# A change to a kernel

A Trainium2 kernel in Tile. Each change is traced through the code before it is run; then its result is given, and at the end why.

## The inputs

From the reference program:

~~~python
D_MODEL = 1024
BATCH = 1
SEQ = 1024
DEPTH = 1
GRID_W = 64
CTX_LEN = 256
DA_HEAD_DIM = 64
DA_V_DIM = 2 * DA_HEAD_DIM
DA_WIDTH = D_MODEL // 2
DA_HEADS = DA_WIDTH // DA_V_DIM
QK_COLS = DA_HEADS * DA_HEAD_DIM
SG_CHUNK = 128
SG_GROUP_DIM = 128
SG_WIDTH = D_MODEL - DA_WIDTH
SG_GROUPS = SG_WIDTH // SG_GROUP_DIM
MIX_WIDTH = DA_WIDTH + SG_WIDTH
KV_LO = 2 * QK_COLS
KV_HI = 4 * QK_COLS + DA_WIDTH
IN_COLS = KV_HI + 2 * SG_WIDTH
Q_BLOCK = 128
ROPE_THETA = 10000.0
MOE_GROUPS = 4
MOE_EXPERTS_PER_GROUP = 8
N_EXPERTS = MOE_GROUPS * MOE_EXPERTS_PER_GROUP
MOE_TOP_K = 2
D_EXPERT = D_MODEL
MOE_BLOCK = 128
EPS = 1e-5
DEEPNORM_ALPHA = (2.0 * DEPTH) ** 0.25
DEEPNORM_BETA = (8.0 * DEPTH) ** -0.25
kernel_name = 'hybrid_diffattn_sgmlp_hmoe_dit_block'
~~~

The reference program's inputs, by name, type and shape:

~~~text
x: float32 [1, 1024, 1024]
c: float32 [1, 1024]
ctx: float32 [1, 256, 1024]
c_ctx: float32 [1024]
w_mod: float32 [1, 1024, 6144]
b_mod: float32 [1, 6144]
w_in: float32 [1, 1024, 2560]
lam_q1: float32 [1, 64]
lam_k1: float32 [1, 64]
lam_q2: float32 [1, 64]
lam_k2: float32 [1, 64]
subln_g: float32 [1, 128]
sg_ln_g: float32 [1, 512]
sg_ln_b: float32 [1, 512]
sg_w: float32 [1, 4, 128, 128]
sg_b: float32 [1, 4, 128]
w_out: float32 [1, 1024, 1024]
ln1_g: float32 [1, 1024]
ln1_b: float32 [1, 1024]
router_group_w: float32 [1, 1024, 4]
router_group_b: float32 [1, 4]
router_expert_w: float32 [1, 1024, 32]
router_expert_b: float32 [1, 32]
exp_w_gate: float32 [1, 32, 1024, 1024]
exp_w_up: float32 [1, 32, 1024, 1024]
exp_w_down: float32 [1, 32, 1024, 1024]
ln2_g: float32 [1, 1024]
ln2_b: float32 [1, 1024]
~~~

## The kernel

This version passes the check below. Parts that the changes do not touch are left out, as marked.

~~~python
import math
from contextlib import ExitStack
import numpy as np
import concourse.bass as bass
import concourse.tile as tile
from concourse import mybir
from concourse._compat import with_exitstack
F32 = mybir.dt.float32
F32R = mybir.dt.float32r
BF = mybir.dt.bfloat16
I32 = mybir.dt.int32
U32 = mybir.dt.uint32
AF = mybir.ActivationFunctionType
OP = mybir.AluOpType
AX = mybir.AxisListType
P = 128
D = 1024
KT = D // P
L = 1024
LC = 256
LK = L + LC
NT = L // P
NKT = LK // P
H = 4
NE = 32
NG = 4
EPG = 8
TCUT = 832
WB = 4, 9, 9
LA, LB = 3, 2
TCUT6 = 512
NGP = 8
EPS = 1e-5
ALPHA = 2.0 ** 0.25
# ... lines 35 to 40 stand in the diff
def hybrid_block_kernel(ctx, tc, x, c, cx, c_ctx, w_mod, b_mod, w_in, lam_q1, lam_k1, lam_q2,
                        lam_k2, subln_g, sg_ln_g, sg_ln_b, sg_w, sg_b, w_out, ln1_g, ln1_b,
                        rg_w, rg_b, re_w, re_b, ew_gate, ew_up, ew_down, ln2_g, ln2_b,
                        rope_cos, rope_sin, out, dbg=None):
    nc = tc.nc
    SB = lambda st, name, side=None: st.enter_context(
        tc.tile_pool(name=name, bufs=1, reuse_waits="tile", **({"side": side} if side else {})))
    PS = lambda st, name, side=None: st.enter_context(
        tc.tile_pool(name=name, bufs=1, reuse_waits="tile", space=bass.MemoryType.PSUM,
                     **({"side": side} if side else {})))
    dram = ctx.enter_context(tc.tile_pool(name="dram", bufs=1, space=bass.MemoryType.DRAM))
    sg_d = dram.tile([4, P, L], F32, name="sg_d")
    v_d = dram.tile([NKT, P, HALF], F32, name="v_d")
    const = SB(ctx, "const")
    ident = const.tile([P, P], F32, name="ident")
    ones = const.tile([P, P], F32, name="ones")
    lam_s = const.tile([P, 2], F32, name="lam_s")
    nlam = const.tile([P, 1], F32, name="nlam")
    eps_t = const.tile([P, 1], F32, name="eps")
    jp = const.tile([P, P], I32, name="jp")
    nc.gpsimd.iota(jp, pattern=[[1, P]], base=0, channel_multiplier=-1)
    nc.vector.tensor_scalar(ident, jp, 0.0, None, op0=OP.is_equal)
    nc.vector.memset(ones, 1.0)
    nc.vector.memset(eps_t, EPS)
    gemm = ExitStack()
    hp = SB(gemm, "hT")
    hH = hp.tile([P, KT, L], F32R, name="hH")
    hL = hp.tile([P, KT, L], F32R, name="hL")
    psg = PS(gemm, "psg")
    bank = lambda: psg.tile([P, HALF], F32, name="bank", tag="bank", bufs=8)
    st = ExitStack()
    wp = SB(st, "wqk")
    xst = ExitStack()
    xp = SB(xst, "xload")
    mod = ExitStack()
# ... lines 76 to 82 left out
    nc.scalar.activation(sc32[:, :, 0:2], sc_raw, AF.Silu)
    nc.scalar.copy(scT, sc32[:, :, 0:2])
    bm = sp.tile([P, HALF], F32, name="bm")
    nc.gpsimd.memset(bm, 0.0)
    for n in range(4):
        nc.scalar.dma_start(bm[32 * n:32 * n + 2], row_bcast(b_mod[0, n * HALF:(n + 1) * HALF], 2))
    xt = {}
    def load_x(i):
        xt[i] = xp.tile([P, D], F32, name=f"xt{i}", tag="xt", bufs=4)
        src = x[0, i * P:(i + 1) * P, :] if i < NT else cx[0, (i - NT) * P:(i - NT + 1) * P, :]
        nc.sync.dma_start(xt[i], src)
# ... lines 94 to 104 left out
    raw = sp.tile([P, KT, HALF], F32, name="raw")
    def xT_bank(tiles, k):
        b = bank()
        for n, i in enumerate(tiles):
            nc.tensor.transpose(b[:, n * P:(n + 1) * P], xt[i][:, k * P:(k + 1) * P], ident)
# ... lines 110 to 116 left out
    for k in range(KT):
        b = xT_bank(range(4), k)
        (nc.vector.tensor_copy if k % 2 else nc.scalar.copy)(raw[:, k, :], b)
    mb = bank()
    for k in range(KT):
        w = wm.pop(k)
        for n in range(4):
            nc.tensor.matmul(mb[32 * n:32 * n + 32], sc32[:, k], w[:, n * HALF:(n + 1) * HALF],
# ... lines 125 to 127 left out
    for j in range(4):
        nc.tensor.transpose(mt[:, j * P:(j + 1) * P], bm[:, j * P:(j + 1) * P], ident)
    mtv = mt.rearrange("p (j s h v) -> p s h j v", j=4, s=2, h=2)
    nc.vector.tensor_copy(shT.rearrange("p (h j) v -> p h j v", h=2), mtv[:, 0, :, :, 0:2])
    nc.vector.tensor_scalar(scp.rearrange("p (h j) v -> p h j v", h=2), mtv[:, 1, :, :, 0:2], 1.0, None, op0=OP.add)
    for k in range(KT):
        f = full(HALF)
        if k % 2:
            nc.scalar.activation(f, raw[:, k, :], AF.Identity, bias=shT[:, k, 0:1], scale=scp[:, k, 0:1])
        else:
            nc.vector.tensor_scalar(f, raw[:, k, :], scp[:, k, 0:1], shT[:, k, 0:1], op0=OP.mult, op1=OP.add)
        nc.scalar.copy(hH[:, k, 0:HALF], f)
        nc.vector.tensor_sub(hL[:, k, 0:HALF], f, hH[:, k, 0:HALF])
    mod.close()
    att = ExitStack()
    kqv = SB(att, "kqv", "right")
    room = lambda name, dt: kqv.tile([P, L], dt, name=name, tag="raw", bufs=12)
    QR, KS = {}, {}
    for p in range(2):
        for j in range(2):
            QR[j, p] = room("qr", F32)
        for h in (2 * p, 2 * p + 1):
            for j in range(2):
                KS[j, h] = room("ks", F32R)
    KC = kqv.tile([P, 2, H, LC], F32R, name="kc", tag="kc", bufs=1)
    ctxp = ExitStack()
# ... lines 154 to 156 left out
    def modulate_rest(tiles, dH, dL, v, k):
        b = xT_bank(tiles, k)
        n = len(tiles) * P
        f = full(HALF)
        if k % 2:
            nc.vector.tensor_scalar(f[:, :n], b[:, :n], scp[:, k, v:v + 1], shT[:, k, v:v + 1], op0=OP.mult, op1=OP.add)
        else:
            nc.scalar.activation(f[:, :n], b[:, :n], AF.Identity, bias=shT[:, k, v:v + 1], scale=scp[:, k, v:v + 1])
        nc.scalar.copy(dH, f[:, :n])
        nc.vector.tensor_sub(dL, f[:, :n], dH)
    qk = ExitStack()
    rp = SB(qk, "rope", "right")
    cosT = rp.tile([P, L], F32, name="cosT")
    sinT = rp.tile([P, L], F32, name="sinT")
    def split_wblk(w):
        wh = wp.tile([P, KT, P], F32R, name="wh", tag="wh", bufs=2)
        wl = wp.tile([P, KT, P], F32R, name="wl", tag="wl", bufs=2)
        for k in range(0, KT, 4):
            nc.scalar.copy(wh[:, k:k + 4], w[:, k:k + 4])
# ... lines 176 to 183 left out
    def rope(b, T, dst):
# ... lines 185 to 190 left out
        if dst is None:
            dst = rp.tile([P, HALF], F32, name="rk", tag="rk", bufs=2)
# ... lines 193 to 211 left out
    md_d = dram.tile([4, D], F32, name="md_d")
    def mod_rows(m2p, qs):
        accs = []
        for q in qs:
            acc = m2p.tile([P, D], F32, name="macc", tag="macc", bufs=2)
# ... lines 217 to 225 left out
        for q, acc in zip(qs, accs):
# ... lines 227 to 233 left out
    rows = None
    for n, (kind, j, p) in enumerate(blocks):
# ... lines 236 to 262 left out
        if n == 0:
            xst.close()
            m2p = SB(xst, "mod2")
            rows = mod_rows(m2p, range(2))
        else:
            next(rows, None)
    for _ in rows:
# ... lines 270 to 303 left out
    rows = mod_rows(SB(m2st, "mod2b", "right"), range(2, 4))
# ... lines 305 to 423 left out
        pool, bufs = (ringW, 8) if k >= 4 else (kqv, 12)
# ... lines 425 to 436 left out
    def prep_ops(h):
        p, e = divmod(h, 2)
        QA[h] = ap_.tile([P, 2, L], F32R, name="QA", tag="QA", bufs=2)
        if e == 0:
            QB[p] = ap_.tile([P, 2, L], F32R, name="QB", tag="QB", bufs=2)
        rows, other = slice(e * 64, e * 64 + 64), slice(64 - e * 64, 128 - e * 64)
        def op(j, t):
            cols = slice(t * HALF, (t + 1) * HALF)
            src = QR[j, p][rows, cols]
            nc.scalar.activation(QA[h][rows, j, cols], src, AF.Copy, scale=0.125)
            nc.scalar.activation(QA[h][other, j, cols], src, AF.Copy, scale=0.125)
            nc.vector.scalar_tensor_tensor(QB[p][rows, j, cols], src, 0.125, QA[h][rows, j, cols],
                                           op0=OP.mult, op1=OP.subtract)
        return [lambda j=j, t=t: op(j, t) for t in range(2) for j in range(2)]
    todo = prep_ops(0)
    for _ in range(2):
        todo.pop(0)()
    V = ap_.tile([P, NKT, HALF], F32, name="V")
# ... lines 455 to 459 left out
    def scores(n, j):
        h, i = units[n]
        p, e = divmod(h, 2)
        rows = slice(e * 64, e * 64 + 64)
        s = pss.tile([P, 3 * HALF], F32, name="S", tag="S", bufs=2)
        q = slice(i * P, (i + 1) * P)
# ... lines 466 to 468 left out
        for a, kt in keys:
            nc.tensor.matmul(s[:, a:a + kt.shape[-1]], QB[p][rows, j, q], kt[rows], start=False, stop=True)
# ... lines 471 to 473 left out
        nc.vector.tensor_reduce(st_[:, j:j + 1], s[:, 0:LK], axis=AX.X, op=OP.max, negate=True)
        pr = ap_.tile([P, LK], F32, name=f"p{j}", tag=f"p{j}", bufs=3 - j)
        acc = s1t[:, h, i:i + 1] if j == 0 else st_[:, 2:3]
        EXP[n, j] = nc.scalar.activation(pr, s[:, 0:LK], AF.Exp, bias=st_[:, j:j + 1], accum_out=acc).ins
        PA[n, j] = pr
        if j == 1:
            nc.vector.reciprocal(st_[:, 3:4], st_[:, 2:3])
            nc.vector.scalar_tensor_tensor(st_[:, 4:5], st_[:, 3:4], nlam, s1t[:, h, i:i + 1], op0=OP.mult, op1=OP.mult)
            MIX[n] = nc.vector.scalar_tensor_tensor(PA[n, 0], pr, st_[:, 4:5], PA[n, 0], op0=OP.mult, op1=OP.add).ins
    def transp(n, *gs):
# ... lines 484 to 487 left out
        for g in gs:
            ks = range(4 * g, min(4 * g + 4, NKT))
            for m, k in enumerate(ks):
                nc.tensor.transpose(bkA[:, m], PA[n, 0][:, k * P:(k + 1) * P], ident)
            nc.scalar.copy(AT[n][:, ks[0]:ks[-1] + 1], bkA[:, 0:len(ks)])
    OP_ = {}
    def av(n, half):
# ... lines 495 to 497 left out
        if half == 0:
            OP_[n] = bkB[:, n % 4]
        for k in range(half * 5, half * 5 + 5):
            nc.tensor.matmul(OP_[n], AT[n][:, k], V[:, k, h * P:(h + 1) * P], start=k == 0, stop=k == NKT - 1)
        if half == 1:
            nc.scalar.copy(oS[h][:, i, :], OP_[n])
            sq = ap_.tile([P, P], F32, name="sq", tag="sq", bufs=2)
            nc.scalar.activation(sq, OP_[n], AF.Square, accum_out=ssq[i >= OB[1]][:, h, i - OB[i >= OB[1]]:i - OB[i >= OB[1]] + 1])
    def out_rms(n):
        st_ = s1t[:, :, OB[n]:OB[n + 1]]
        nc.vector.tensor_mul(st_, st_, st_)
        nc.vector.scalar_tensor_tensor(ssq[n], st_, EPS * P, ssq[n], op0=OP.mult, op1=OP.add)
# ... lines 510 to 513 left out
    def gate_fetch():
        G0["f"] = ap_.tile([P, 2, L], F32, name="QA", tag="QA", bufs=2)[:, 0, 0:HALF].rearrange("p (g t) -> p g t", g=4)
        nc.sync.dma_start(G0["f"], sg_d.rearrange("g c t -> c g t")[:, :, 0:P])
    def gate_split():
        e = ap_.tile([P, 2, L], F32R, name="QB", tag="QB", bufs=2)
        MH[0, 1] = [e[:, 1, t * HALF:(t + 1) * HALF].rearrange("p (g t) -> p g t", g=4) for t in range(2)]
        nc.scalar.copy(MH[0, 1][0], G0["f"])
        nc.vector.tensor_sub(MH[0, 1][1], G0["f"], MH[0, 1][0])
    MH, Y, R = {}, {}, {}
    def gate_mm(part):
        if part == 0:
            Y[0] = pso.tile([P, D], F32, name="y", tag="y", bufs=3)
        hi, lo = MH[0, 1]
        steps = [(k, lhs, rhs) for k in KORD[:4] for lhs, rhs in ((hi, WH[k]), (hi, WL[k]), (lo, WH[k]))]
        for n_, (k, lhs, rhs) in list(enumerate(steps))[4 * part:4 * part + 4]:
            for n in range(2):
                sl = slice(n * HALF, (n + 1) * HALF)
                nc.tensor.matmul(Y[0][:, sl], lhs[:, k % 4], rhs[:, sl], start=n_ == 0, stop=False)
    fetch_at = {4: 4, 6: 5, 8: 6, 14: 7, 15: 0, 16: 1, 22: 2, 24: 3}
    split_at = {6: 4, 8: 5, 14: 6, 15: 7, 16: 0, 22: 1, 24: 2, 26: 3}
    for n in range(NU + 3):
# ... lines 535 to 549 left out
        if 0 < n < NU:
            with tc.issue_after(EXP[n, 0]), tc.issue_after(MIX[n - 1]):
                if todo:
                    todo.pop(0)()
# ... lines 554 to 560 left out
            pst.close()
            pso = PS(pst, "pso")
        if n >= NU:
            gate_mm(n - NU)
    out_rms(1)
    ast.close()
    rout = ExitStack()
    post = SB(rout, "post", "right")
    LG = post.tile([P, NT, NGP + NE], F32, name="LG")
    g2b = post.tile([P, D], F32, name="g2b")
    POS1 = post.tile([P, NT, NE], F32, name="POS1")
    RH = post.tile([P, NT, NE, 5], BF, name="RH")
    RI = post.tile([P, NT, 2], BF, name="RI")
    slot1 = post.tile([P, P], F32, name="slot1")
    ovend = post.tile([P, NE], F32, name="ovend")
    ovst = post.tile([P, NE], F32, name="ovst")
    nov = post.tile([P, 1], I32, name="nov")
# ... lines 578 to 586 stand in the diff
        d = [(e - 1, "d", k) for k in range(KT)] if e else []
        if e < NE and e:
            seq = g[:4]
            for k in range(5):
                seq += [d[k]] + g[4 + 2 * k:6 + 2 * k]
            seq += g[14:] + d[5:]
            stream += seq
        else:
            stream += g + d
    rings = [(kqv, "raw", 4), (mid, "wor", 2), (mid, "g1b", 1), (mid, "o0", 2), (mid, "o1", 2),
             (ringW, "raw", 8), (kqv, "raw", 8)]
    slots = [r for r in rings for _ in range(r[2])]
    NSLOT = len(slots)
# ... lines 600 to 611 stand in the diff
    pstp = PS(tpst, "pstp", "right")
    tpo = lambda: pstp.tile([P, 4, P], F32, name="tpo", tag="tpo", bufs=2)
    def mix_part(i, part):
        hi = lp.tile([P, 4, P], F32R, name="mh", tag="mh", bufs=4)
        lo = lp.tile([P, 4, P], F32R, name="ml", tag="ml", bufs=4)
        f = lp.tile([P, 4, P], F32, name="mf", tag="mf", bufs=3)
        if part:
            nc.sync.dma_start(f, sg_d.rearrange("g c t -> c g t")[:, :, i * P:(i + 1) * P])
            nc.scalar.copy(hi, f)
            nc.vector.tensor_sub(lo, f, hi)
        else:
            n = int(i >= OB[1])
            for h in range(H):
                nc.vector.tensor_scalar(f[:, h], oS[h][:, i], orms[n][:, h, i - OB[n]:i - OB[n] + 1], None, op0=OP.mult)
            b = tpo()
            for h in range(H):
                nc.tensor.transpose(b[:, h], f[:, h], ident)
            nc.scalar.activation(hi, b, AF.Copy, scale=sub)
            nc.vector.scalar_tensor_tensor(lo, b, sub, hi, op0=OP.mult, op1=OP.subtract)
        MH[i, part] = hi, lo
    def out_mm(i, part):
# ... lines 633 to 635 left out
        hi, lo = MH.pop((i, part))
        ks = KORD[:4] if part else KORD[4:]
        steps = [(k, lhs, rhs) for k in ks for lhs, rhs in ((hi, WH[k]), (hi, WL[k]), (lo, WH[k]))]
# ... lines 639 to 641 left out
        for (k, lhs, rhs), n in halves:
            sl = slice(n * HALF, (n + 1) * HALF)
            nc.tensor.matmul(y[:, sl], lhs[:, k % 4], rhs[:, sl], start=k == 4 and rhs is WH[k] and lhs is hi,
                             stop=k == 3 and lhs is lo)
    def ln_stats(pool, r, n):
        st_ = pool.tile([P, 2, 6], F32, name="bs", tag="bs", bufs=n)
        mv_ = pool.tile([P, 4], F32, name="mv_", tag="mv_", bufs=n)
        for m in range(2):
            nc.vector.bn_stats(st_[:, m], r[:, m * HALF:(m + 1) * HALF])
# ... lines 651 to 653 left out
        nc.vector.scalar_tensor_tensor(mv_[:, 3:4], mv_[:, 0:1], -1.0, mv_[:, 2:3], op0=OP.mult, op1=OP.mult)
# ... lines 655 to 666 left out
    for n, a in enumerate((ln1_g[0], ln1_b[0], md_d[2], md_d[1])):
        nc.sync.dma_start(ab8[:, n], a.rearrange("(k p) -> k p", p=P))
    nc.vector.scalar_tensor_tensor(ab8[:, 0], ab8[:, 2], 1.0, ab8[:, 0], op0=OP.add, op1=OP.mult)
    nc.vector.scalar_tensor_tensor(ab8[:, 1], ab8[:, 2], 1.0, ab8[:, 1], op0=OP.add, op1=OP.mult)
    nc.vector.tensor_add(ab8[:, 1], ab8[:, 1], ab8[:, 3])
    b = tpo()
    for n in range(2):
        nc.tensor.transpose(b[:, 0, n * KT:(n + 1) * KT], ab8[:, n], ident[0:KT, 0:KT])
# ... lines 675 to 681 left out
    for n, w in enumerate((rw2, rwb)):
        nc.vector.tensor_mul(w, rw, abT[:, n, :, None].to_broadcast([P, KT, NL]))
        nc.vector.tensor_reduce(rsum[:, n], w.rearrange("p k e -> p e k"), axis=AX.X, op=OP.add)
    rb = lp.tile([P, 2, NGP + NE], F32, name="rb")
    nc.gpsimd.memset(rb, -3e38)
    nc.sync.dma_start(rb[:, 1, 0:NG], row_bcast(rg_b[0]))
    nc.sync.dma_start(rb[:, 1, NGP:], row_bcast(re_b[0]))
# ... lines 689 to 691 left out
    nc.vector.tensor_copy(rb[:, 0], bsum[:, 0:NGP + NE])
    nc.vector.tensor_add(rb[:, 1], bsum[:, NGP + NE:], rb[:, 1])
# ... lines 694 to 696 left out
    nc.sync.dma_start(ga, row_bcast(ln1_g[0]))
    nc.sync.dma_start(ba, row_bcast(ln1_b[0]))
    nc.sync.dma_start(SC2, row_bcast(md_d[2]))
    nc.sync.dma_start(SH2, row_bcast(md_d[1]))
# ... lines 701 to 704 left out
    nc.vector.scalar_tensor_tensor(SC2, SC2, 1.0, ga, op0=OP.add, op1=OP.mult)
    nc.vector.tensor_scalar(ga, ga, ALPHA, None, op0=OP.mult)
    nc.vector.tensor_scalar(ba, ba, ALPHA, None, op0=OP.mult)
    nc.sync.dma_start(g2b, row_bcast(md_d[3]))
# ... lines 709 to 714 left out
    def residual(i):
        R[i] = X1.pop(i)
        y = Y.pop(i)
        for sl in (slice(0, HALF), slice(HALF, D)) if i == NT - 1 else (slice(0, D),):
            RES[i] = nc.vector.scalar_tensor_tensor(R[i][:, sl], R[i][:, sl], ALPHA, y[:, sl], op0=OP.mult, op1=OP.add)
    def logits(i):
        r = R[i]
        tT = lp.tile([P, KT, P], F32, name="tT", tag="tT", bufs=2)
        for g in range(2):
            b = tpo()
            for m in range(4):
                nc.tensor.transpose(b[:, m], r[:, (4 * g + m) * P:(4 * g + m + 1) * P], ident)
            nc.scalar.copy(tT[:, 4 * g:4 * g + 4], b)
# ... lines 728 to 732 left out
    def norm1(i):
# ... lines 734 to 738 left out
        for eng, sl in ((nc.vector, slice(0, cut)), (nc.gpsimd, slice(cut, D))):
# ... lines 740 to 743 left out
        if i == NT - 1:
            for _ in range(LB):
                load_chunk(LATE.pop(0))
        nc.gpsimd.tensor_mul(r, r, ga)
        nc.gpsimd.tensor_add(r, r, ba)
        (nc.gpsimd if i < NT - 1 else nc.sync).dma_start(f_d[i * P:(i + 1) * P, :], r)
    def finish(i):
        residual(i)
        lg = logits(i)
        mv_ = MV[i] = ln_stats(lp, R[i], 2)
        off = lp.tile([P, NGP + NE], F32, name="off", tag="off", bufs=2)
        nc.vector.scalar_tensor_tensor(off, rb[:, 0], mv_[:, 3:4], rb[:, 1], op0=OP.mult, op1=OP.add)
        nc.vector.scalar_tensor_tensor(LG[:, i], lg, mv_[:, 2:3], off, op0=OP.mult, op1=OP.add)
    nc.gpsimd.iota(slot1, pattern=[[1, P]], base=1, channel_multiplier=0, allow_small_or_imprecise_dtypes=True)
    nc.gpsimd.iota(iotae, pattern=[[1, NE]], base=0, channel_multiplier=0, allow_small_or_imprecise_dtypes=True)
    gid = lp.tile([P, NG, EPG], F32, name="gid")
    nc.gpsimd.iota(gid, pattern=[[1, NG], [0, EPG]], base=0, channel_multiplier=0, allow_small_or_imprecise_dtypes=True)
    pcol = lp.tile([P, 1], F32, name="pcol")
    nc.gpsimd.iota(pcol, pattern=[[0, 1]], base=0, channel_multiplier=1, allow_small_or_imprecise_dtypes=True)
    before = post.tile([P, P], BF, name="before")
    nc.vector.tensor_scalar(before, jp, 0.0, None, op0=OP.is_gt)
    nc.vector.memset(onesb, 1.0)
    for i in range(NT):
        nc.gpsimd.memset(RH[:, i, :, 0], float(P * (i - NE)))
        nc.gpsimd.memset(RI[:, i, 0:1], float(P * (i - NE)))
    nc.vector.tensor_copy(RH[:, :, :, 1], pcol[:, :, None].to_broadcast([P, NT, NE]))
# ... lines 770 to 777 stand in the diff
        em = post.tile([P, NE], F32, name="em", tag="em", bufs=2)
        nc.vector.max(GX[:, i], LG[:, i, 0:NGP])
        nc.vector.max_index(ix, GX[:, i], LG[:, i, 0:NGP])
        nc.vector.tensor_copy(xf[:, 0:1], ix[:, 0:1])
        nc.vector.tensor_scalar(em, gid.rearrange("p g e -> p (g e)"), xf[:, 0:1], -1e30, op0=OP.not_equal, op1=OP.mult)
        nc.vector.tensor_add(em, em, LG[:, i, NGP:])
        nc.vector.max(EX[:, i], em)
        nc.vector.max_index(ix, EX[:, i], em)
        nc.vector.tensor_copy(xf[:, 1:3], ix[:, 0:2])
        nc.vector.tensor_scalar(A1[:, i], iotae, xf[:, 1:2], None, op0=OP.is_equal)
        nc.vector.tensor_scalar(A2[:, i], iotae, xf[:, 2:3], None, op0=OP.is_equal)
        nc.vector.tensor_add(Ab[:, i], A1[:, i], A2[:, i])
    def weights():
        gd, gs, e2, w1, w2 = (post.tile([P, NT, n], F32, name=a) for a, n in
                              (("gd", NG), ("gs", 1), ("e2", 1), ("w1", 1), ("w2", 1)))
        bc = lambda t_, n: t_.to_broadcast([P, NT, n])
        nc.vector.tensor_sub(gd, LG[:, :, 0:NG], bc(GX[:, :, 0:1], NG))
        nc.scalar.activation(gd, gd, AF.Exp)
        nc.vector.tensor_sub(e2, EX[:, :, 1:2], EX[:, :, 0:1])
        nc.scalar.activation(e2, e2, AF.Exp)
        nc.vector.tensor_reduce(gs, gd, axis=AX.X, op=OP.add)
        nc.vector.scalar_tensor_tensor(w1, e2, 1.0, gs, op0=OP.add, op1=OP.mult)
        nc.vector.reciprocal(w1, w1)
        nc.vector.tensor_mul(w2, w1, e2)
        nc.vector.tensor_mul(A1, A1, bc(w1, NE))
        nc.vector.tensor_mul(A2, A2, bc(w2, NE))
        nc.vector.tensor_add(A1, A1, A2)
        for n in range(3):
            nc.vector.tensor_copy(RH[:, :, :, 2 + n], A1)
            if n < 2:
                nc.vector.tensor_sub(A1, A1, RH[:, :, :, 2 + n])
    EARLY = NT - 2
    for n in range(3):
        load_x1(n)
    for j in range(waves[1]):
        load_chunk(j)
    LATE = list(range(waves[-2], NSLOT))
    for n, (i, part) in enumerate(seq):
        if n + 4 < len(seq):
            nxt = seq[n + 4]
        else:
            nxt = None
        out_mm(i, part)
        if nxt:
            mix_part(*nxt)
        if not part:
            load_x1(i + 3)
            if i == NT - 2:
                for j in range(waves[1], waves[-2]):
                    load_chunk(j)
            if i == NT - 1:
                for _ in range(LA):
                    load_chunk(LATE.pop(0))
            finish(i)
            norm1(i)
# ... lines 833 to 852 stand in the diff
    for a in XE:
        nc.gpsimd.memset(a, 0.0)
    lst.close()
# ... lines 856 to 907 stand in the diff
            sl = slice(4 * g, 4 * g + 4)
            for m in range(4):
# ... lines 910 to 941 stand in the diff
            b = tpb()
            sl = slice(4 * g, 4 * g + 4)
            for m in range(4):
                nc.tensor.transpose(b[:, m], HID[e][:, (4 * g + m) * P:(4 * g + m + 1) * P], ident)
# ... lines 946 to 979 stand in the diff
        split_chunk(1)
# ... lines 981 to 1013 stand in the diff
            h_T(NE - 1)
    l2g, l2b = [mid.tile([P, D], F32, name="raw", tag="wor", bufs=2) for _ in range(2)]
    nc.sync.dma_start(l2g, row_bcast(ln2_g[0]))
    nc.sync.dma_start(l2b, row_bcast(ln2_b[0]))
    mst.close()
# ... lines 1019 to 1025 stand in the diff
        em_ = op_.tile([P, NE], F32, name="em_")
# ... lines 1027 to 1040 stand in the diff
        nc.vector.tensor_reduce(pc, pw, axis=AX.X, op=OP.add)
        nc.vector.tensor_scalar(pc, pc, sm[:, 1:2], None, op0=OP.subtract)
        rw_ = op_.tile([P, NT, 5, NE], F32, name="rw_")
        rh_ = op_.tile([P, NT, 5], F32, name="rh_")
        rhb = op_.tile([P, NT, 5], BF, name="rhb")
        for i in range(NT):
            nc.vector.tensor_mul(rw_[:, i], RH[:, i].rearrange("p e c -> p c e"), em_[:, None, :].to_broadcast([P, 5, NE]))
        nc.vector.tensor_reduce(rh_, rw_, axis=AX.X, op=OP.add)
        nc.vector.tensor_copy(rhb, rh_)
        oh_ = op_.tile([P, NT, P], BF, name="oh_")
        nc.vector.tensor_tensor(oh_, pc[:, :, None].to_broadcast([P, NT, P]),
                                slot1[:, None, :].to_broadcast([P, NT, P]), op=OP.is_equal)
# ... lines 1053 to 1059 stand in the diff
            hi = op_.tile([P, KT, P], F32R, name=tag + "h")
            lo = op_.tile([P, KT, P], F32R, name=tag + "l")
            for g in range(2):
                b = pov.tile([P, 4, P], F32, name="otp", tag="otp", bufs=1)
                sl = slice(4 * g, 4 * g + 4)
                for m in range(4):
                    nc.tensor.transpose(b[:, m], srct[:, (4 * g + m) * P:(4 * g + m + 1) * P], ident)
                nc.scalar.copy(hi[:, sl], b)
                nc.vector.tensor_sub(lo[:, sl], b, hi[:, sl])
            return hi, lo
        def product(w, mh, ml, name):
            acc = pov.tile([P, D], F32, name=name)
            for k in range(KT):
                r = op_.tile([P, D], F32, name="orw", tag="orw", bufs=4)
                nc.sync.dma_start(r, w[0, bass.ds(er, 1), k * P:(k + 1) * P, :].rearrange("o p e -> (o p) e"))
                hi = op_.tile([P, D], F32R, name="ohi", tag="ohi", bufs=2)
                lo = op_.tile([P, D], F32R, name="olo", tag="olo", bufs=2)
                nc.scalar.copy(hi, r)
                nc.vector.tensor_sub(lo, r, hi)
                for lhs, rhs, first, last in ((mh, hi, True, False), (mh, lo, False, False), (ml, hi, False, True)):
                    for n in range(2):
                        sl = slice(n * HALF, (n + 1) * HALF)
                        nc.tensor.matmul(acc[:, sl], lhs[:, k], rhs[:, sl], start=first and k == 0, stop=last and k == KT - 1)
            return acc
        xh, xl = halves(oxe, "ox")
        ag = product(ew_gate, xh, xl, "oag")
        au = product(ew_up, xh, xl, "oau")
        hs = op_.tile([P, D], F32, name="ohs")
        nc.scalar.activation(hs, ag, AF.Silu)
        hid = op_.tile([P, D], F32, name="ohid")
        nc.vector.tensor_mul(hid, hs, au)
        hh, hl = halves(hid, "oh")
        ad = product(ew_down, hh, hl, "oad")
        ys = op_.tile([P, D], F32, name="oys")
        nc.vector.scalar_tensor_tensor(ys, ad, wv_, g2b, op0=OP.mult, op1=OP.mult)
        add_rows(ys, idx)
        nc.vector.tensor_scalar(bcnt, bcnt, 1.0, None, op0=OP.add)
    ost.close()
    tst = ExitStack()
    tp_ = SB(tst, "tail")
    rr = []
    for i in range(NT):
        rr.append(tp_.tile([P, D], F32, name=f"f{i}"))
        nc.sync.dma_start(rr[i], f_d[i * P:(i + 1) * P, :])
# ... lines 1104 to 1119 left out
def _rope_tables():
    half, width, theta = 16, 64, np.float32(10000.0)
    inv = theta ** (-np.arange(half, dtype=np.float32) / np.float32(half))
    pos = np.arange(L)
    row, col = (pos // width).astype(np.float32), (pos % width).astype(np.float32)
    d = np.arange(P) % (4 * half)
    ang = np.where((d < 2 * half)[:, None], row[None, :] * inv[d % half][:, None], col[None, :] * inv[d % half][:, None])
    sign = np.where(d % (2 * half) < half, -1.0, 1.0).astype(np.float32)
    ang = ang.astype(np.float32)
    return np.cos(ang), np.sin(ang) * sign[:, None]
def kernel(**inputs):
# ... lines 1131 to 1134 left out
    for name in _INS:
        a = np.ascontiguousarray(inputs[name])
        arrays[f"in_{name}_dram"] = a
        args.append(nc.dram_tensor(f"in_{name}_dram", a.shape, mybir.dt.from_np(a.dtype), kind="ExternalInput").ap())
    for name, a in zip(("rope_cos", "rope_sin"), _rope_tables()):
        a = np.ascontiguousarray(a, dtype=np.float32)
        arrays[f"{name}_dram"] = a
        args.append(nc.dram_tensor(f"{name}_dram", a.shape, F32, kind="ExternalInput").ap())
    args.append(nc.dram_tensor("out_0_dram", (1, L, D), F32, kind="ExternalOutput").ap())
# ... lines 1144 to 1147 left out
~~~

## The check

Each version is built for the chip and then run in the instruction-level simulator with its race detector on. The run must end, and the outputs must be finite and agree with the reference within bounds. A version can fail by a data race, a semaphore race, a deadlock, NaN or inf, wrong values, a read of memory that it has not written, or a refusal by the build. The simulator fills memory that was never written with NaN and refuses most reads of bytes that still belong to an earlier tile. Tile gives a tile its slot at its first write; tiles of one tag take their slots in the order in which the code first writes them, while other ready work may be reordered; a deadlock over slots is found when the kernel is built. The race detector takes semaphore waits and drains, with what follows from them, as order. Queue order serves between TensorE's matmuls and transposes, except in the row-tile case below; on another engine it does not order a compute instruction's write after an earlier compute instruction's read, whatever the distance. It also counts as data races, when nothing orders them, two engines on one PSUM bank and 32-partition quadrant, reads included; two matmuls from different row tiles of one tiling mode into one bank and quadrant; and two Pool instructions in which different Q7 cores both read or both write the same 16 partitions, the cores being counted from each operand's start partition. A wait on an engine's compute instruction covers its earlier compute instructions. Most reads of SBUF or PSUM bytes last written under another tensor's name are refused, padding included.

## Change 1, to the kernel above

~~~diff
--- before.py
+++ after.py
@@ -35,6 +35,8 @@
 LAM_INIT = 0.8 - 0.6
 HALF = 512
 RINGA = 5
+NBIG = 18
+SMALL = 64
 def row_bcast(ap, n=P):
     return bass.AP(tensor=ap.tensor, offset=ap.offset, ap=[[0, n]] + [list(a) for a in ap.ap])
 @with_exitstack
@@ -578,9 +580,25 @@
     iotae = post.tile([P, NE], F32, name="iotae")
     bcnt = post.tile([P, 1], F32, name="bcnt")
     onesb = post.tile([P, P], BF, name="onesb")
+    identb = post.tile([P, NE], BF, name="identb")
     Ab = post.tile([P, NT, NE], BF, name="Ab")
+    POS0 = post.tile([P, NT], F32, name="POS0")
+    kb = post.tile([P, NE], F32, name="kb")
+    rkrow = post.tile([P, NE], F32, name="rkrow")
+    prow = post.tile([P, NE], F32, name="prow")
+    pint = post.tile([P, NE], I32, name="pint")
+    half = post.tile([P, 1], F32, name="half")
     t_d = dram.tile([L, D], F32, name="t_d")
     f_d = dram.tile([L, D], F32, name="f_d")
+    turns = [(0, False), (NBIG, True), (NBIG + 1, True)]
+    big, small = list(range(1, NBIG)), list(range(NBIG + 2, NE))
+    nb, ns, done = len(big), len(small), 0
+    for n in range(nb + ns):
+        if (n + 1) * ns // (nb + ns) > done:
+            turns.append((small[done], True))
+            done += 1
+        else:
+            turns.append((big[n - done], False))
     stream = []
     for e in range(NE + 1):
         g = [(e, m, k) for k in range(KT) for m in "gu"] if e < NE else []
@@ -600,12 +618,20 @@
     waves = [sum(r[2] for r in rings[:n]) for n in range(len(rings) + 1)]
     rawc = {}
     src = {"g": ew_gate, "u": ew_up, "d": ew_down}
+    EXPERT = {}
     def load_chunk(j):
         if j < len(stream):
             e, m, k = stream[j]
             pool, tag, bufs = slots[j % NSLOT]
             rawc[j] = pool.tile([P, D], F32, name="raw", tag=tag, bufs=12 if pool is kqv else bufs)
-            nc.sync.dma_start(rawc[j], src[m][0, e, k * P:(k + 1) * P, :])
+            rows = slice(k * P, (k + 1) * P)
+            if e == 0:
+                nc.sync.dma_start(rawc[j], src[m][0, 0, rows, :])
+                return
+            if e not in EXPERT:
+                r = turns[e][0]
+                EXPERT[e] = nc.sync.value_load(pint[0:1, r:r + 1], min_val=0, max_val=NE - 1)
+            nc.sync.dma_start(rawc[j], src[m][0, bass.ds(EXPERT[e], 1), rows, :].rearrange("o p e -> (o p) e"))
     lst = ExitStack()
     lp = SB(lst, "ln1")
     tpst = ExitStack()
@@ -770,8 +796,12 @@
     nc.vector.tensor_copy(RI[:, :, 1:2], pcol[:, :, None].to_broadcast([P, NT, 1]))
     GX = post.tile([P, NT, 8], F32, name="GX")
     EX = post.tile([P, NT, 8], F32, name="EX")
-    A1 = post.tile([P, NT, NE], F32, name="A1")
-    A2 = post.tile([P, NT, NE], F32, name="A2")
+    A12 = post.tile([P, 2, NT, NE], F32, name="A12")
+    A1, A2 = A12[:, 0], A12[:, 1]
+    nc.gpsimd.iota(kb, pattern=[[-1, NE]], base=NE - 1, channel_multiplier=0, allow_small_or_imprecise_dtypes=True)
+    nc.gpsimd.memset(kb[:, 0:1], float(1 << 20))
+    nc.vector.tensor_copy(identb, ident[:, 0:NE])
+    nc.vector.tensor_scalar(half, pcol, float(SMALL), None, op0=OP.is_ge)
     def route(i):
         ix = post.tile([P, 8], U32, name="ix", tag="ix", bufs=2)
         xf = post.tile([P, 4], F32, name="xf", tag="xf", bufs=2)
@@ -833,20 +863,18 @@
             route(i)
     tpst.close()
     pst.close()
-    for j in LATE:
-        load_chunk(j)
     psr_st = ExitStack()
     psr = PS(psr_st, "psr")
     for n, (a, b_) in enumerate(((0, EARLY), (EARLY, NT))):
-        pos = psr.tile([P, b_ - a, NE], F32, name=f"pos{n}")
+        pos = psr.tile([P, b_ - a, 1], F32, name=f"pos{n}")
         for i in range(a):
-            nc.tensor.matmul(pos, onesb, Ab[:, i:i + 1].to_broadcast([P, b_ - a, NE]), start=i == 0, stop=False)
+            nc.tensor.matmul(pos, onesb, Ab[:, i:i + 1, 0:1].to_broadcast([P, b_ - a, 1]), start=i == 0, stop=False)
         for i in range(a, b_):
-            nc.tensor.matmul(pos[:, i - a], before, Ab[:, i], start=i == 0, stop=i == b_ - 1)
+            nc.tensor.matmul(pos[:, i - a], before, Ab[:, i, 0:1], start=i == 0, stop=i == b_ - 1)
             if i + 1 < b_:
-                nc.tensor.matmul(pos[:, i + 1 - a:], onesb, Ab[:, i:i + 1].to_broadcast([P, b_ - 1 - i, NE]),
+                nc.tensor.matmul(pos[:, i + 1 - a:], onesb, Ab[:, i:i + 1, 0:1].to_broadcast([P, b_ - 1 - i, 1]),
                                  start=False, stop=False)
-        nc.vector.scalar_tensor_tensor(POS1[:, a:b_], pos, 1.0, Ab[:, a:b_], op0=OP.add, op1=OP.mult)
+        nc.vector.scalar_tensor_tensor(POS0[:, a:b_], pos[:, :, 0], 1.0, Ab[:, a:b_, 0], op0=OP.add, op1=OP.mult)
     psr_st.close()
     XE2 = kqv.tile([P, 2, D], F32, name="xe", tag="kc", bufs=1)
     XE = [XE2[:, i] for i in range(2)]
@@ -856,52 +884,80 @@
     mst = ExitStack()
     mp = SB(mst, "moe")
     psm = PS(mst, "psm")
+    slot2 = mp.tile([P, P], F32, name="slot2")
+    enum = mp.tile([NE, P], BF, name="enum")
+    g2h = mp.tile([P, HALF], F32, name="g2h")
+    nc.gpsimd.iota(slot2, pattern=[[0, 2], [1, SMALL]], base=1, channel_multiplier=0, allow_small_or_imprecise_dtypes=True)
+    nc.gpsimd.iota(enum, pattern=[[0, P]], base=0, channel_multiplier=1, allow_small_or_imprecise_dtypes=True)
+    for n in range(2):
+        nc.gpsimd.dma_start(g2h[n * SMALL:(n + 1) * SMALL], row_bcast(md_d[3, n * HALF:(n + 1) * HALF], SMALL))
     tpb = lambda: psm.tile([P, 4, P], F32, name="tpm", tag="tpm", bufs=2)
     IDX, WV, XH, XL = {}, {}, {}, {}
     SPLIT = {}
     OOB = float(P * NE)
-    def onehot(e, parts=((0, NT),)):
+    def onehot(e):
         oh = mp.tile([P, NT, P], BF, name="oh", tag="oh", bufs=2)
-        for a, b_ in parts:
-            nc.vector.tensor_tensor(oh[:, a:b_], POS1[:, a:b_, e:e + 1].to_broadcast([P, b_ - a, P]),
+        r, small_ = turns[e]
+        nc.vector.tensor_tensor(oh, POS1[:, :, r:r + 1].to_broadcast([P, NT, P]),
+                                (slot2 if small_ else slot1)[:, None, :].to_broadcast([P, NT, P]), op=OP.is_equal)
+        return oh
+    def onehot0():
+        oh = mp.tile([P, NT, P], BF, name="oh", tag="oh", bufs=2)
+        for a, b_ in ((0, EARLY), (EARLY, NT)):
+            nc.vector.tensor_tensor(oh[:, a:b_], POS0[:, a:b_, None].to_broadcast([P, b_ - a, P]),
                                     slot1[:, None, :].to_broadcast([P, b_ - a, P]), op=OP.is_equal)
         return oh
     LASTIDX = [None]
-    def slot_rows(pool, tv, n):
+    def slot_rows(pool, tv, n, small_=False):
         ts = pool.tile([P, 2], F32, name="ts", tag="ts", bufs=n)
         tf = pool.tile([P, 1], F32, name="tf", tag="tf", bufs=n)
         idx = pool.tile([P, 1], I32, name="idx", tag="idx", bufs=8 * n)
         nc.vector.tensor_copy(ts, tv)
         nc.vector.scalar_tensor_tensor(tf, ts[:, 0:1], OOB, ts[:, 1:2], op0=OP.add, op1=OP.add)
         LASTIDX[0] = nc.vector.tensor_copy(idx, tf)
-        return idx
+        if not small_:
+            return idx, idx
+        idh = pool.tile([P, 1], I32, name="idh", tag="idh", bufs=8 * n)
+        nc.vector.scalar_tensor_tensor(idh, tf, 2.0, half, op0=OP.mult, op1=OP.add)
+        return idx, idh
     def slot_weights(pool, tv, n):
         tw = pool.tile([P, 3], F32, name="tw", tag="tw", bufs=n)
         wv = pool.tile([P, 1], F32, name="wv", tag="wv", bufs=8 * n)
         nc.vector.tensor_copy(tw, tv)
         nc.vector.scalar_tensor_tensor(wv, tw[:, 0:1], tw[:, 1:2], tw[:, 2:3], op0=OP.add, op1=OP.add)
         return wv
-    def fetch(dst, idx):
+    def fetch(dst, idx, n=P):
         nc.gpsimd.indirect_dma_start(
             out=dst, out_offset=None, in_=t_d[:, :],
-            in_offset=bass.IndirectOffsetOnAxis(ap=idx[:, 0:1], axis=0), bounds_check=L - 1, oob_is_err=False)
-    def add_rows(ys, idx):
+            in_offset=bass.IndirectOffsetOnAxis(ap=idx[0:n, 0:1], axis=0), bounds_check=L - 1, oob_is_err=False)
+    def add_rows(ys, idx, parts=1):
         nc.gpsimd.indirect_dma_start(
-            out=f_d[:, :], out_offset=bass.IndirectOffsetOnAxis(ap=idx[:, 0:1], axis=0),
-            in_=ys, in_offset=None, bounds_check=L - 1, oob_is_err=False, compute_op=OP.add)
+            out=f_d.rearrange("l (h e) -> (l h) e", h=parts),
+            out_offset=bass.IndirectOffsetOnAxis(ap=idx[:, 0:1], axis=0),
+            in_=ys, in_offset=None, bounds_check=L * parts - 1, oob_is_err=False, compute_op=OP.add)
     def look_up(oh, cols):
         tv = tpb()[:, 0, 0:cols[0].shape[-1]]
         for i in range(NT):
             nc.tensor.matmul(tv, oh[:, i], cols[i], start=i == 0, stop=i == NT - 1)
         return tv
     def table(e, oh):
-        tv = look_up(oh, [RH[:, i, e] for i in range(NT)])
-        IDX[e] = slot_rows(mp, tv[:, 0:2], 2)
+        r, small_ = turns[e]
+        tv = look_up(oh, [RH[:, i, r] for i in range(NT)])
+        IDX[e] = slot_rows(mp, tv[:, 0:2], 2, small_)
         WV[e] = slot_weights(mp, tv[:, 2:5], 2)
     def gather(e):
-        fetch(XE[e % 2], IDX[e])
+        n = SMALL if turns[e][1] else P
+        fetch(XE[e % 2][0:n], IDX[e][0], n)
     def x_T(e):
-        XH[e] = mp.tile([P, KT, P], F32R, name="xh", tag="xh", bufs=2)
+        xh = mp.tile([P, KT, P], F32R, name="xh", tag="xh", bufs=2) if not turns[e][1] else None
+        if xh is None:
+            XH[e] = mp.tile([P, KT, SMALL], F32, name="xf", tag="xh", bufs=2)
+            b = tpb().rearrange("p a (h t) -> p (a h) t", h=2)
+            for k in range(KT):
+                nc.tensor.transpose(b[:, k], XE[e % 2][0:SMALL, k * P:(k + 1) * P], ident[0:SMALL, 0:SMALL])
+            nc.scalar.copy(XH[e], b)
+            return
+        XH[e] = xh
         XL[e] = mp.tile([P, KT, P], F32R, name="xl", tag="xl", bufs=2)
         for g in range(2):
             b = tpb()
@@ -910,32 +966,49 @@
                 nc.tensor.transpose(b[:, m], XE[e % 2][:, (4 * g + m) * P:(4 * g + m + 1) * P], ident)
             nc.scalar.copy(XH[e][:, sl], b)
             nc.vector.tensor_sub(XL[e][:, sl], b, XH[e][:, sl])
+    FREED, NEXT = set(), [0]
+    def room_free(j):
+        FREED.add(j)
+        while NEXT[0] in FREED:
+            load_chunk(NEXT[0] + NSLOT)
+            NEXT[0] += 1
     def split_chunk(j):
-        if j >= len(stream):
+        if j >= len(stream) or turns[stream[j][0]][1]:
             return
         r = rawc.pop(j)
         hi = mp.tile([P, D], F32R, name="chi", tag="chi", bufs=4)
         lo = mp.tile([P, D], F32R, name="clo", tag="clo", bufs=4)
         nc.scalar.copy(hi, r)
-        if j % 5 == 4:
-            nc.gpsimd.tensor_sub(lo, r, hi)
-        else:
-            nc.vector.tensor_sub(lo, r, hi)
+        nc.vector.tensor_sub(lo, r, hi)
         SPLIT[j] = (hi, lo)
-        load_chunk(j + NSLOT)
+        room_free(j)
     def chunk_mm(j, acc, mh, ml, k):
         hi, lo = SPLIT.pop(j)
         for lhs, rhs, first, last in ((mh, hi, True, False), (mh, lo, False, False), (ml, hi, False, True)):
             for n in range(2):
                 sl = slice(n * HALF, (n + 1) * HALF)
                 nc.tensor.matmul(acc[:, sl], lhs[:, k], rhs[:, sl], start=first and k == 0, stop=last and k == KT - 1)
+    def chunk_small(j, acc, lhs, k):
+        r = rawc.pop(j)
+        for n in range(2):
+            nc.tensor.matmul(acc[n * SMALL:(n + 1) * SMALL, 0:HALF], lhs, r[:, n * HALF:(n + 1) * HALF],
+                             start=k == 0, stop=k == KT - 1)
+        room_free(j)
     ACC = {}
     HH, HL, HID = {}, {}, {}
     def act_mul(e):
-        HID[e] = mp.tile([P, D], F32, name="hid", tag="hid", bufs=1)
-        nc.scalar.activation(HID[e], ACC["g"], AF.Silu)
-        nc.vector.tensor_mul(HID[e], HID[e], ACC["u"])
+        n = HALF if turns[e][1] else D
+        HID[e] = mp.tile([P, D], F32, name="hid", tag="hid", bufs=1)[:, 0:n]
+        nc.scalar.activation(HID[e], ACC["g"][:, 0:n], AF.Silu)
+        nc.vector.tensor_mul(HID[e], HID[e], ACC["u"][:, 0:n])
     def h_T(e):
+        if turns[e][1]:
+            HH[e] = mp.tile([P, 4, 2, SMALL], F32, name="hf", tag="hh", bufs=1)
+            b = tpb()
+            for m in range(4):
+                nc.tensor.transpose(b[:, m], HID[e][:, m * P:(m + 1) * P], ident)
+            nc.scalar.copy(HH[e].rearrange("p m h t -> p m (h t)"), b)
+            return
         HH[e] = mp.tile([P, KT, P], F32R, name="hh", tag="hh", bufs=1)
         HL[e] = mp.tile([P, KT, P], F32R, name="hl", tag="hl", bufs=1)
         for g in range(2):
@@ -946,34 +1019,81 @@
             nc.scalar.copy(HH[e][:, sl], b)
             nc.vector.tensor_sub(HL[e][:, sl], b, HH[e][:, sl])
     def y_out(e):
-        ys = mp.tile([P, D], F32, name="ys", tag="ys", bufs=2)
-        nc.vector.scalar_tensor_tensor(ys, ACC["d"], WV[e], g2b, op0=OP.mult, op1=OP.mult)
-        add_rows(ys, IDX[e])
+        small_ = turns[e][1]
+        n = HALF if small_ else D
+        ys = mp.tile([P, D], F32, name="ys", tag="ys", bufs=1)[:, 0:n]
+        nc.vector.scalar_tensor_tensor(ys, ACC["d"][:, 0:n], WV[e], g2h if small_ else g2b, op0=OP.mult, op1=OP.mult)
+        add_rows(ys, IDX[e][1], 2 if small_ else 1)
+    def rank_experts():
+        b = tpb()
+        cnt = b[:, 0, 0:NE]
+        for i in range(NT):
+            nc.tensor.matmul(cnt, onesb, Ab[:, i, :], start=i == 0, stop=i == NT - 1)
+        key = mp.tile([P, NE], F32, name="key", tag="key", bufs=1)
+        kd = mp.tile([NE, NE], F32, name="kd", tag="kd", bufs=1)
+        kc = mp.tile([NE, 2], F32, name="kcol", tag="kcol", bufs=1)
+        rb = mp.tile([NE, P], BF, name="rkb", tag="rkb", bufs=1)
+        ob = mp.tile([NE, NE], BF, name="rko", tag="rko", bufs=1)
+        nc.vector.scalar_tensor_tensor(key, cnt, float(NE), kb, op0=OP.mult, op1=OP.add)
+        nc.vector.tensor_mul(kd, key[0:NE], ident[0:NE, 0:NE])
+        nc.vector.tensor_reduce(kc[:, 0:1], kd, axis=AX.X, op=OP.add)
+        nc.vector.tensor_scalar(kd, key[0:NE], kc[:, 0:1], None, op0=OP.is_gt)
+        nc.vector.tensor_reduce(kc[:, 1:2], kd, axis=AX.X, op=OP.add)
+        nc.vector.tensor_scalar(ob, iotae[0:NE], kc[:, 1:2], None, op0=OP.is_equal)
+        nc.vector.tensor_scalar(rb, onesb[0:NE], kc[:, 1:2], None, op0=OP.mult)
+        perm, rk = b[:, 1, 0:NE], b[:, 2, 0:NE]
+        nc.tensor.matmul(perm, enum, ob, start=True, stop=True)
+        nc.vector.tensor_copy(pint, perm)
+        nc.tensor.matmul(rk, rb, identb[0:NE], start=True, stop=True)
+        nc.vector.tensor_copy(rkrow, rk)
+        nc.vector.tensor_copy(prow, pint)
+    def by_rank():
+        w = mp.tile([P, 2 * NT, NE], F32, name="a12w", tag="hid", bufs=1)
+        rk = mp.tile([P, 2 * NT], F32, name="rk12", tag="rk12", bufs=1)
+        a = A12.rearrange("p c i e -> p (c i) e")
+        nc.vector.tensor_mul(w, a, rkrow[:, None, :].to_broadcast([P, 2 * NT, NE]))
+        nc.vector.tensor_reduce(rk, w, axis=AX.X, op=OP.add)
+        nc.vector.tensor_tensor(a, rk[:, :, None].to_broadcast([P, 2 * NT, NE]),
+                                iotae[:, None, :].to_broadcast([P, 2 * NT, NE]), op=OP.is_equal)
+        nc.vector.tensor_add(Ab, A1, A2)
+    def places():
+        pos = tpb().rearrange("p a q -> p (a q)")[:, 0:NT * NE].rearrange("p (i e) -> p i e", i=NT)
+        for i in range(NT):
+            nc.tensor.matmul(pos[:, i], before, Ab[:, i], start=i == 0, stop=i == NT - 1)
+            if i + 1 < NT:
+                nc.tensor.matmul(pos[:, i + 1:], onesb, Ab[:, i:i + 1].to_broadcast([P, NT - 1 - i, NE]),
+                                 start=False, stop=False)
+        nc.vector.scalar_tensor_tensor(POS1, pos, 1.0, Ab, op0=OP.add, op1=OP.mult)
     def overflow_table():
         cnt = tpb()[:, 0, 0:NE]
         for i in range(NT):
             nc.tensor.matmul(cnt, onesb, Ab[:, i, :], start=i == 0, stop=i == NT - 1)
-        full_at = post.tile([P, NT - 1], F32, name="full_at")
-        nc.gpsimd.iota(full_at, pattern=[[P, NT - 1]], base=P, channel_multiplier=0, allow_small_or_imprecise_dtypes=True)
-        cns = post.tile([P, NE], F32, name="cns")
-        nc.vector.tensor_copy(cns, cnt)
-        more = post.tile([P, NE, NT - 1], F32, name="more")
-        nc.vector.tensor_tensor(more, cns[:, :, None].to_broadcast([P, NE, NT - 1]),
-                                full_at[:, None, :].to_broadcast([P, NE, NT - 1]), op=OP.is_gt)
-        nblk = post.tile([P, NE], F32, name="nblk")
+        full_at = mp.tile([P, NT], F32, name="full_at")
+        nc.gpsimd.iota(full_at, pattern=[[P, NT]], base=0, channel_multiplier=0, allow_small_or_imprecise_dtypes=True)
+        room = mp.tile([P, NE], F32, name="room")
+        nc.gpsimd.memset(room, float(P))
+        nc.gpsimd.memset(room[:, NBIG:], float(SMALL))
+        cns = mp.tile([P, NE], F32, name="cns")
+        nc.vector.tensor_sub(cns, cnt, room)
+        more = mp.tile([P, NE, NT], F32, name="more", tag="ys", bufs=1)
+        nc.vector.tensor_tensor(more, cns[:, :, None].to_broadcast([P, NE, NT]),
+                                full_at[:, None, :].to_broadcast([P, NE, NT]), op=OP.is_gt)
+        nblk = mp.tile([P, NE], F32, name="nblk")
         nc.vector.tensor_reduce(nblk, more, axis=AX.X, op=OP.add)
-        none = post.tile([P, NE], F32, name="none")
+        none = mp.tile([P, NE], F32, name="none")
         nc.vector.memset(none, 0.0)
         nc.vector.tensor_tensor_scan(ovend, nblk, none, 0.0, op0=OP.add, op1=OP.add)
         nc.vector.tensor_sub(ovst, ovend, nblk)
+        nc.vector.scalar_tensor_tensor(ovst, ovst, float(P), room, op0=OP.mult, op1=OP.subtract)
         nc.vector.tensor_copy(nov, ovend[:, NE - 1:NE])
         nc.vector.memset(bcnt, 0.0)
-    first = []
-    for e in range(2):
-        with tc.issue_after(LASTIDX[0].ins) if e else ExitStack():
-            first.append(onehot(e, ((0, EARLY), (EARLY, NT))))
-        IDX[e] = slot_rows(mp, look_up(first[e], [RI[:, i] for i in range(NT)]), 2)
-        gather(e)
+    first = onehot0()
+    IDX[0] = slot_rows(mp, look_up(first, [RI[:, i] for i in range(NT)]), 2)
+    gather(0)
+    with tc.issue_after(LASTIDX[0].ins):
+        rank_experts()
+    for j in LATE:
+        load_chunk(j)
     x_T(0)
     with tc.issue_after(LASTIDX[0].ins):
         split_chunk(0)
@@ -981,33 +1101,42 @@
     oh = None
     for j, (e, m, k) in enumerate(stream):
         split_chunk(j + 2)
+        small_ = turns[e][1]
         if k == 0:
             ACC[m] = psm.tile([P, D], F32, name="acc" + m)
-        if m == "d":
+        if small_:
+            chunk_small(j, ACC[m], HH[e][:, k % 4, k // 4] if m == "d" else XH[e][:, k], k)
+        elif m == "d":
             chunk_mm(j, ACC[m], HH[e], HL[e], k)
         else:
             chunk_mm(j, ACC[m], XH[e], XL[e], k)
         if m == "u":
             if k == 0 and e:
                 h_T(e - 1)
-            if (e, k) == (0, 0):
-                with tc.issue_after(LASTIDX[0].ins):
+            if e == 0:
+                if k == 0:
+                    by_rank()
+                if k == 1:
+                    places()
+                if k == 2:
                     weights()
-                for i in range(2):
-                    WV[i] = slot_weights(mp, look_up(first[i], [RH[:, n, i, 2:5] for n in range(NT)]), 2)
+                    WV[0] = slot_weights(mp, look_up(first, [RH[:, n, 0, 2:5] for n in range(NT)]), 2)
+                if k == 3:
+                    oh = onehot(1)
+                if k == 4:
+                    table(1, oh)
+                    gather(1)
             if (e, k) == (1, 5):
                 overflow_table()
-            if k == 1 and e + 2 < NE:
-                oh = onehot(e + 2)
-            if k == 3 and e + 2 < NE:
-                table(e + 2, oh)
-                gather(e + 2)
+            if k == 1 and 0 < e < NE - 1:
+                oh = onehot(e + 1)
+            if k == 3 and 0 < e < NE - 1:
+                table(e + 1, oh)
+                gather(e + 1)
             if k == 6 and e + 1 < NE:
                 x_T(e + 1)
             if k == 7:
                 act_mul(e)
-                if e == NE - 1:
-                    pass
         if m == "d" and k == KT - 1:
             y_out(e)
         if m == "d" and k == KT - 1 and e == NE - 2:
@@ -1019,7 +1148,7 @@
     ost = ExitStack()
     op_ = SB(ost, "over")
     pov = PS(ost, "pov")
-    n_over = nc.values_load(nov[0:1, 0:1], min_val=0, max_val=2 * L // P - 1)
+    n_over = nc.values_load(nov[0:1, 0:1], min_val=0, max_val=2 * L // P + NE)
     oxe = op_.tile([P, D], F32, name="oxe")
     nc.gpsimd.memset(oxe, 0.0)
     with tc.For_i(0, n_over, 1):
@@ -1027,14 +1156,14 @@
         sm = op_.tile([P, 4], F32, name="sm")
         nc.vector.tensor_scalar(em_, ovend, bcnt[:, 0:1], None, op0=OP.is_le)
         nc.vector.tensor_reduce(sm[:, 0:1], em_, axis=AX.X, op=OP.add)
+        nc.vector.tensor_scalar(em_, iotae, sm[:, 0:1], None, op0=OP.is_equal)
+        emv = op_.tile([P, 2, NE], F32, name="emv")
+        nc.vector.tensor_mul(emv[:, 0], em_, ovst)
+        nc.vector.tensor_mul(emv[:, 1], em_, prow)
+        nc.vector.tensor_reduce(sm[:, 1:3], emv, axis=AX.X, op=OP.add)
         ei = op_.tile([P, 1], I32, name="ei")
-        nc.vector.tensor_copy(ei, sm[:, 0:1])
-        nc.vector.tensor_scalar(em_, iotae, sm[:, 0:1], None, op0=OP.is_equal)
-        emv = op_.tile([P, NE], F32, name="emv")
-        nc.vector.tensor_mul(emv, em_, ovst)
-        nc.vector.tensor_reduce(sm[:, 1:2], emv, axis=AX.X, op=OP.add)
-        nc.vector.tensor_sub(sm[:, 1:2], bcnt, sm[:, 1:2])
-        nc.vector.tensor_scalar(sm[:, 1:2], sm[:, 1:2], 1.0, float(P), op0=OP.add, op1=OP.mult)
+        nc.vector.tensor_copy(ei, sm[:, 2:3])
+        nc.vector.scalar_tensor_tensor(sm[:, 1:2], bcnt, float(P), sm[:, 1:2], op0=OP.mult, op1=OP.subtract)
         pw = op_.tile([P, NT, NE], F32, name="pw")
         pc = op_.tile([P, NT], F32, name="pc")
         nc.vector.tensor_mul(pw, POS1, em_[:, None, :].to_broadcast([P, NT, NE]))
@@ -1053,7 +1182,7 @@
         tv = pov.tile([P, 5], F32, name="tv")
         for i in range(NT):
             nc.tensor.matmul(tv, oh_[:, i], rhb[:, i], start=i == 0, stop=i == NT - 1)
-        idx, wv_ = slot_rows(op_, tv[:, 0:2], 1), slot_weights(op_, tv[:, 2:5], 1)
+        (idx, _), wv_ = slot_rows(op_, tv[:, 0:2], 1), slot_weights(op_, tv[:, 2:5], 1)
         fetch(oxe, idx)
         er = nc.sync.value_load(ei[0:1, 0:1], min_val=0, max_val=NE - 1)
         def halves(srct, tag):
~~~

### Trace

1. Hunks in order.
- Constants `NBIG = 18`, `SMALL = 64`.
- New `post` tiles `identb`, `POS0`, `kb`, `rkrow`, `prow`, `pint`, `half`, and the list `turns`.
- `load_chunk`: for a turn e above 0, the expert number comes from `nc.sync.value_load(pint[0:1, r:r + 1])` and indexes the weight DMA.
- `A12` replaces `A1`, `A2`, and `kb`, `identb`, `half` are filled.
- The LATE loads move from after `pst.close()` to after `rank_experts()`, and positions are computed for column 0 only.
- The `moe` phase gets `slot2`, `enum`, `g2h`, `onehot0`, small-turn branches, `room_free`, `chunk_small`, `rank_experts`, `by_rank`, `places` and a new overflow table.
- The main loop gets a new order. The overflow loop takes the expert from `prow`.

2. `turns`, run by hand. Entries 0, 1, 2 are (0, False), (18, True), (19, True). `big` has 17 members and `small` has 12 (20 to 31), so 29 more follow, 32 in total. At n=0, 12//29 = 0 gives big[0]=1. At n=2, 36//29 = 1 > 0 gives small[0]=20. At n=28, 348//29 = 12 gives the last small. Every rank appears once.

3. `stream`. For e=0, g has 16 entries and d is empty, so j = 0..15 belong to turn 0. For e=1, `seq = g[:4]` puts (1,g,0), (1,u,0), (1,g,1), (1,u,1) at j = 16..19. Then j=20 is (0,d,0) and j=21, 22 are (1,g,2), (1,u,2).

4. `rings` has bufs 4, 2, 1, 2, 2, 8, 8, so NSLOT = 27 and `waves` = [0, 4, 6, 7, 9, 11, 19, 27]. Therefore `waves[1]` = 4 and `waves[-2]` = 19.

5. Who writes `pint` before its first read? The only write is `nc.vector.tensor_copy(pint, perm)` in `rank_experts`. That function is called after `gather(0)`, well past the router loop. `pint` is new in this diff, so no unchanged left-out line can write it.

6. Who reads it first? The router loop has `if i == NT - 2: for j in range(waves[1], waves[-2]): load_chunk(j)`, that is j = 4..18.
- j = 4..15 have e=0 and return at the static DMA.
- j = 16 is (1,g,0): `e not in EXPERT` holds, `turns[1][0]` = 18, and the code issues `value_load(pint[0:1, 18:19], min_val=0, max_val=31)`.
- j = 17 and 18 reuse that register.

At that point in the program no instruction has written `pint`. Tile derives dependencies from the order in which the code issues accesses, so the later copy is a write after this read, not its producer. No scheduling freedom puts the copy first.

7. Does the moved LATE loop protect those chunks? It covers range(19, 27) only. At i == NT-1, `for _ in range(LA)` pops 19, 20, 21 and `norm1` pops 22, 23, still before `rank_experts`. Chunks 19, 21, 22 and 23 therefore also carry turn 1's expert. Only 24..26 follow the ranking. EXPERT[1] is cached, so even those use the same early register. The fault stands on every schedule. The bytes read are either unwritten (NaN fill) or left by an earlier tile at that address. A NaN pattern read as int32 is also outside 0..31.

8. Remaining places. Ranking: `key` = 32·cnt + 31 − e, and expert 0 gets 2^20, so keys differ and expert 0 has rank 0. The largest, 1024·32 + 2^20, is exact in fp32. `perm` = enumᵀ·ob gives the expert of rank r, `rk` gives the rank of expert e, and both use integers up to 31, exact in bf16. The formulas hold.

9. PSUM in `rank_experts`: `cnt`, `perm` and `rk` share one bank. `start=True` for `perm` clears bits but not data, as the Trainium skill's PSUM page states, and the `cnt` group is already complete. Its reader is traced earlier and Tile serialises same-bank pairs of engines. No loss.

10. `places`: `start` at i=0 clears the bank's bits. The onesb product then overwrites columns of 1..7, and later ones add. There are 256 fp32 columns, half a bank.

11. `chunk_small`: the outputs are partitions 0:64 and 64:128 of one bank. These are different quadrants, so each k=0 start clears only its own pair. Both have K=128, thus one row tile. `XH` and `rawc` are both F32. In `h_T`, the transpose column (h, t) holds hidden feature 512h + 128m + q, and `HH[e][:, k % 4, k // 4]` picks h = k//4, m = k%4. The indices agree.

12. Small scatter: `idh` = 2·row + half against `(l h)` rows, bound 2047. Empty slots give 8192 or 8193 and are skipped. Indices within one DMA are unique, because each half has its own parity.

13. `room_free` advances only over consecutive freed chunks. With `split_chunk(j + 2)` running ahead of small turns, a freed big chunk waits in `FREED` until its predecessors are done. Loads stay in order, and no wait points forward.

14. Overflow: `ovst` = 128·start − room, and sm[1] = 128·bcnt − that = 128·(bcnt − start) + room, the right offset past the first block. The expert id comes from `prow`. `memset(room)` followed by `memset(room[:, NBIG:])` touches the same partitions with the same cores.

15. Weighing. The ranking, small-turn and overflow work read consistent. The register capacity for 31 `value_load`s on the sync engine is not something the Trainium skill states. The certain fault, on every schedule and earlier than any of these, is the read of `pint[0, 18]` from `load_chunk(16)` before its only write. The forecast is a failure by a read of memory never written. A refusal at build, since the tile has no slot before its first write, is the second possibility.

Verdict before the run: it reads memory that it has not written, or goes out of bounds (chance of passing: 4 in 100).

### Result

The version read memory that it had not written, or went out of bounds.

~~~text
RuntimeError: Attempt to read data for sbuf tensor pint_4211 (id: 518) accessed memory that's potentially conflicting with
  - aT_4128 (line 489, id: 497)
~~~

## Trying a fix

Steps 5 to 7 found it: the refused `pint_4211` read is turn 1's `value_load`, first issued for chunk 16, while the bytes still belong to `aT_4128`. Chunks 16 to 23 must wait for `rank_experts()`; issuing them there also keeps ring order.

~~~diff
--- before.py
+++ after.py
@@ -768,7 +768,4 @@
                 eng.tensor_add(t[:, sl], t[:, sl], SH2[:, sl])
         nc.sync.dma_start(t_d[i * P:(i + 1) * P, :], t)
-        if i == NT - 1:
-            for _ in range(LB):
-                load_chunk(LATE.pop(0))
         nc.gpsimd.tensor_mul(r, r, ga)
         nc.gpsimd.tensor_add(r, r, ba)
@@ -842,5 +839,5 @@
     for j in range(waves[1]):
         load_chunk(j)
-    LATE = list(range(waves[-2], NSLOT))
+    LATE = list(range(2 * KT, NSLOT))
     for n, (i, part) in enumerate(seq):
         if n + 4 < len(seq):
@@ -854,9 +851,6 @@
             load_x1(i + 3)
             if i == NT - 2:
-                for j in range(waves[1], waves[-2]):
+                for j in range(waves[1], 2 * KT):
                     load_chunk(j)
-            if i == NT - 1:
-                for _ in range(LA):
-                    load_chunk(LATE.pop(0))
             finish(i)
             norm1(i)
~~~

Chunks 4 to 15 all belong to expert 0 and stay early. Chunks 16 to 26 now follow the write of `pint`, and still precede `split_chunk(0)`, which loads chunk 27, so each tag keeps its order and no tile is added. What remains is what the first fault hid: the dynamic weight DMAs, the small turns and the overflow arithmetic have never run. Their recount holds, so a pass is likelier than not. Chance of passing: 66 in 100.

The patched version passed the check.

The pass confirms that no expert lookup now precedes the ranking, and that the hidden small-turn and overflow code meets the check on the inputs run. How often the overflow loop runs, if at all, depends on those inputs (`n_over`), so the pass does not show that its body ran. No chip ran this version. It cures the fault, but "Chunks 16 to 23 must wait for `rank_experts()`" is false for 20, `(0,d,0)`, and 23, `(0,d,1)`: both take the static DMA. Deferring them keeps stream order and gives up their prefetch ahead of the ranking.

## Why change 1 failed

The rule is in the check's text: most reads of bytes last written under another tensor's name are refused, this one among them. Tile takes dependencies from the order of the code, so a write issued after a read cannot be its producer. The passing kernel indexed weights with the static `e`, so its prefetches needed no ranking.

A chip would be harmed too, by the code's own order (not run): the register takes stale bytes, so turn 1's weights come from an arbitrary or out-of-range expert.

The trace in hindsight. The forecast was right. Steps 5 and 6 decided it. Step 7 is false in "Chunks 19, 21, 22 and 23 therefore also carry turn 1's expert". Chunk 23 is `(0,d,1)`, because `seq` puts `d[1]` after `g[4:6]`, so of these four 19, 21 and 22 do. Its "even those use the same early register" is false for chunk 26, which is `(0,d,2)` and takes the static DMA; 24 and 25 use that register. Step 7 also left open whether the bytes were unwritten or an earlier tile's; the message settles that they were an earlier tile's. The patched version keeps the ranking, small-turn and overflow code, and its pass clears step 15's doubt on register capacity for the build and simulator only.

To carry over. When a static index becomes a value computed at run time, list every prefetch issued before the instruction that writes it, expanding interleaved streams chunk by chunk, and check that none needs the value.
